# Transformer layer: two gated FFNs around attention and a gated recurrent mixer

A Trainium2 kernel in Tile, and a series of changes to it. Each change is traced through the code, then its result is given.

The layer runs a gated feed-forward block, a mixer over two sequence halves (attention and a gated recurrence, merged by gates), and a second feed-forward block. A weight product takes three float32r matmuls per `k`, in `mm3` or written out: operands are split into a rounded high part and a remainder. `Weights` streams weight units in a fixed plan through two `wraw`, four `whi` and four `wlo` slots: DMA, a high-part copy and a vector subtraction. In `mix`, queued generators supply projections while attention and recurrence code is issued, and `bg` holds norms that `pump()` advances one yield at a time. Large activations share the single-buffer tags `s0`, `s1` and `s2`, and Tile orders accesses by the order in which the code issues them.

## The inputs

The reference program's inputs, by name, type and shape:

~~~text
x: float32 [1, 1024, 1024]
ffn1_norm: float32 [1, 1024]
ffn1_w_gate: float32 [1, 1024, 2816]
ffn1_w_up: float32 [1, 1024, 2816]
ffn1_w_down: float32 [1, 2816, 1024]
mix_norm: float32 [1, 1024]
w_in: float32 [1, 1024, 6672]
b_in: float32 [1, 6672]
attn_sinks: float32 [1, 16]
mlstm_conv: float32 [1, 4, 1024]
mlstm_head_norm: float32 [1, 8, 128]
w_proj_attn: float32 [1, 1024, 1024]
w_proj_mlstm: float32 [1, 1024, 1024]
w_out: float32 [1, 1024, 1024]
ffn2_norm: float32 [1, 1024]
ffn2_w_gate: float32 [1, 1024, 2816]
ffn2_w_up: float32 [1, 1024, 2816]
ffn2_w_down: float32 [1, 2816, 1024]
final_norm: float32 [1024]
~~~

## The kernel

This version passes the check below. Parts that the changes do not touch are left out, as marked.

~~~python
from contextlib import ExitStack
import numpy as np
import concourse.bacc as bacc
import concourse.bass as bass
import concourse.tile as tile
from concourse import mybir
from concourse._compat import with_exitstack
from concourse.bass_utils import run_bass_kernel_spmd
F32 = mybir.dt.float32
R32 = mybir.dt.float32r
AF = mybir.ActivationFunctionType
OP = mybir.AluOpType
AX = mybir.AxisListType
PSUM = bass.MemoryType.PSUM
D = 1024
KT = D // 128
S = 1024
HS = S // 2
FT = 2816 // 128
GROUPS = (6, 6, 5, 5)
UNIT = D
EPS = 1e-6
NEG = -1e30
NF = 42
AV_K = (slice(0, 3), slice(3, 6), slice(6, 8))
ATT_US = 1.5
GATE_US = 5.2
LM_US = 2.6
G1_FILL = (range(0, 1), range(1, 3), range(3, 5), range(5, 8))
ATT_FILL = (range(0, 6), range(6, 8))
T_AQ, T_AK, T_MQ, T_MK, T_MO, T_G = 0, 8, 10, 14, 18, 26
class Weights:
    def __init__(self, nc, pool):
        self.nc, self.pool = nc, pool
        self.plan, self.raw, self.parts = [], {}, {}
        self.loaded = self.split = self.whole = self.next = 0
        self.pool_copies = False
    def load_to(self, n):
        while self.loaded < min(n, len(self.plan)):
            key, src = self.plan[self.loaded]
            a, b = src.shape[1:]
            raw = self.pool.tile([128, UNIT], F32, name="wraw", bufs=2)
            v = raw[:, :a * b].rearrange("p (a b) -> p a b", b=b)
            self.nc.sync.dma_start(v, src)
            self.raw[self.loaded] = v
            self.loaded += 1
    def hi_to(self, n):
        n = min(n, len(self.plan))
        self.load_to(n)
        while self.split < n:
            v = self.raw.pop(self.split)
            a, b = v.shape[1:]
            hi = self.pool.tile([128, UNIT], R32, name="whi", bufs=4)
            hv = hi[:, :a * b].rearrange("p (a b) -> p a b", b=b)
            if self.pool_copies:
                self.nc.gpsimd.tensor_copy(hv, v)
            else:
                self.nc.scalar.activation(hv, v, AF.Copy)
            self.parts[self.split] = (hv, v)
            self.split += 1
    def split_to(self, n):
        n = min(n, len(self.plan))
        self.hi_to(n)
        while self.whole < n:
            hv, v = self.parts[self.whole]
            a, b = v.shape[1:]
            lo = self.pool.tile([128, UNIT], R32, name="wlo", bufs=4)
            lv = lo[:, :a * b].rearrange("p (a b) -> p a b", b=b)
            self.nc.vector.tensor_sub(lv, v, hv.bitcast(F32))
            self.parts[self.whole] = (hv, lv)
            self.whole += 1
            self.load_to(self.whole + 2)
    def mid(self):
        self.split_to(self.split)
    def get(self, key, ahead=2):
        i = self.next
        assert self.plan[i][0] == key, (self.plan[i][0], key)
        self.next += 1
        self.split_to(i + ahead)
        self.hi_to(i + 1 + ahead)
        return self.parts.pop(i)
@with_exitstack
def layer(ctx, tc, I, out):
    nc = tc.nc
    ctx.enter_context(tc.manual_schedule())
    consts = ctx.enter_context(tc.tile_pool(name="consts", bufs=1))
    slots = ctx.enter_context(tc.tile_pool(name="slots", bufs=1))
    wpool = ctx.enter_context(tc.tile_pool(name="wpool", bufs=1))
    dram = ctx.enter_context(tc.tile_pool(name="dram", bufs=1, space=bass.MemoryType.DRAM))
    W = Weights(nc, wpool)
    def plan_ffn(n):
        gu, dn = I[f"gu{n}"], I[f"dn{n}"]
        f0 = 0
        for g, G in enumerate(GROUPS):
            for f in range(f0, f0 + G):
                for w in range(2):
                    W.plan.append(((n, "gu", f, w), gu[f, :, w]))
            for r in range(2 if g == len(GROUPS) - 1 else 1):
                for d in range(KT):
                    W.plan.append(((n, "dn", g, d), dn[d, :, f0:f0 + G]))
            f0 += G
    def plan_tile(t):
        W.plan.append((("in", t), I["win"][t]))
    def plan_mv(t):
        for k in range(2):
            W.plan.append((("mv", t, k), I["wmv"][t, k]))
# ... lines 107 to 134 left out
    def const(name, shape, dt=F32):
        return consts.tile(shape, dt, name=name)
    gains = const("gains", [128, 4, KT])
    nc.scalar.dma_start(gains, I["gains"])
    mean = const("mean", [128, 2])
    nc.vector.memset(mean, 1.0 / D)
# ... lines 141 to 143 left out
    iot = slots.tile([128, 16 * HS], F32, name="s2")
    iot, iot2 = iot[:, :256], iot[:, 256:512]
    nc.gpsimd.iota(iot, pattern=[[1, 256]], base=0, channel_multiplier=-1, allow_small_or_imprecise_dtypes=True)
    nc.vector.tensor_scalar(ident, iot[:, :128], 0.0, None, op0=OP.is_equal)
    xd = dram.tile([2, 128, KT, HS], F32, name="xd")
    def late_consts():
        def cc(name, shape, dt=F32):
            return const(name, [128] + shape, dt)
        binf = cc("binf", [NF])
        nc.scalar.dma_start(binf, I["binf"])
        bav = cc("bav", [272])
        nc.scalar.dma_start(bav, bass.AP(tensor=I["bav"].tensor, offset=I["bav"].offset, ap=[[0, 128], [1, 272]]))
        sink = cc("sink", [16])
        nc.scalar.dma_start(sink, bass.AP(tensor=I["sinks"].tensor, offset=I["sinks"].offset, ap=[[0, 128], [1, 16]]))
        conv = cc("conv", [8, 4])
        nc.scalar.dma_start(conv, I["conv"])
        hgain = cc("hgain", [8])
        nc.scalar.dma_start(hgain, I["hgain"])
        bhalf = cc("bhalf", [NF])
        nc.vector.tensor_scalar(bhalf, binf, 0.5, None, op0=OP.mult)
        identr = cc("identr", [128], R32)
        amask = cc("amask", [2, 256])
        lmask = cc("lmask", [128], R32)
        selr = cc("selr", [8], R32)
        self_ = cc("self", [8])
        j0, j1 = iot, iot2
        nc.vector.tensor_copy(identr, ident)
        nc.vector.tensor_scalar(lmask, j0[:, :128], 0.0, NEG, op0=OP.is_lt, op1=OP.mult)
        nc.vector.tensor_scalar(j1, j0, 0.0, None, op0=OP.is_gt)
        nc.vector.scalar_tensor_tensor(j1, j0, 128.0, j1, op0=OP.is_le, op1=OP.mult)
        nc.vector.tensor_scalar(amask[:, 0], j1, -1.0, -NEG, op0=OP.add, op1=OP.mult)
        nc.vector.tensor_copy(amask[:, 1], amask[:, 0])
        nc.vector.memset(amask[:, 1, :128], NEG)
        nc.vector.tensor_copy(self_, ident[:, 0:8])
        for q in range(1, 4):
            nc.vector.tensor_add(self_, self_, ident[:, 32 * q:32 * q + 8])
        nc.vector.tensor_copy(selr, self_)
        psel = cc("psel", [4, 2, 64], R32)
        nc.vector.tensor_copy(psel, self_.rearrange("p (t s) -> p t s", s=2)[:, :, :, None].to_broadcast([128, 4, 2, 64]))
        gmask = cc("gmask", [4])
        gsel = cc("gsel", [8])
        gselT = cc("gselT", [4, 8])
        nc.vector.tensor_reduce(gmask, ident[:, :32].rearrange("p (c h) -> p c h", c=4), axis=AX.X, op=OP.add)
        nc.vector.tensor_add(gsel, ident[:, 0:8], ident[:, 8:16])
        for q in range(2, 4):
            nc.vector.tensor_add(gsel, gsel, ident[:, 8 * q:8 * q + 8])
        nc.vector.tensor_copy(gselT, ident[:, None, 0:8].to_broadcast([128, 4, 8]))
        kh = dram.tile([128, 4, 2, 128], F32, name="kh")
        vh = dram.tile([128, 4, 128], F32, name="vh")
        return binf, bav, sink, conv, hgain, bhalf, identr, amask, lmask, selr, psel, gmask, gsel, gselT, kh, vh
    def nbufs(p):
        return 2 if p in two else 4
    two = []
    bg = []
    def pump():
        for g in list(bg):
            try:
                next(g)
            except StopIteration:
                bg.remove(g)
    def drain():
        while bg:
            pump()
    def stats(pool, acc, x, first):
        sq = pool.tile([128, HS], F32, name="nsq", bufs=nbufs(pool))
        nc.scalar.activation(acc if first else sq, x, AF.Square)
        if not first:
            nc.vector.tensor_add(acc, acc, sq)
    def rstd_of(pool, psum, acc):
        ps = psum.tile([128, 4, 2], F32, name="mm")
        for b in range(4):
            nc.tensor.matmul(ps[:, b], acc[:, 128 * b:128 * b + 128], mean, start=True, stop=True)
        v = pool.tile([128, 4], F32, name="nv", bufs=1)
        nc.vector.tensor_scalar(v, ps[:, :, 0], EPS, None, op0=OP.add)
        nc.gpsimd.tensor_tensor(v, v, mhalf[:, :4], op=OP.pow)
        yield
        ps = psum.tile([128, HS], F32, name="mm")
        for b in range(4):
            nc.tensor.transpose(ps[:, 128 * b:128 * b + 128], v[:, b:b + 1].to_broadcast([128, 128]), ident)
        r = pool.tile([128, HS], F32, name="nr", bufs=1)
        nc.scalar.activation(r, ps, AF.Copy)
        yield r
    def norm(pool, psum, xs, which, H, acc=None):
        if acc is None:
            acc = pool.tile([128, HS], F32, name="nacc", bufs=2)
            for k in range(KT):
                stats(pool, acc, xs(k), k == 0)
                if k % 2:
                    yield
        for r in rstd_of(pool, psum, acc):
            yield
        for k in range(KT):
            t = pool.tile([128, HS], F32, name="nsq", bufs=nbufs(pool))
            nc.vector.scalar_tensor_tensor(t, xs(k), gains[:, which, k:k + 1], r, op0=OP.mult, op1=OP.mult)
            nc.scalar.activation(H[:, k, 0], t, AF.Copy)
            nc.vector.tensor_sub(H[:, k, 1], t, H[:, k, 0].bitcast(F32))
            yield
    def slot(i, shape, dt=R32):
        return slots.tile([128] + shape, dt, name=f"s{i}")
    def mm3(ps, hi, lo, xh, xl, first, last):
        nc.tensor.matmul(ps, hi, xh, start=first, stop=False)
        nc.tensor.matmul(ps, hi, xl, start=False, stop=False)
        nc.tensor.matmul(ps, lo, xh, start=False, stop=last)
    def ffn(n, pool, psum, X, H, done):
        gs0 = 0
        for g, G in enumerate(GROUPS):
            ga = slot(2 if n == 1 else 1, [4, 2, S])
            gb = pool.tile([128, 2, 2, S], R32, name="gb", bufs=1)
            def gv(i):
                return ga[:, i] if i < 4 else gb[:, i - 4]
            for i in range(G):
                f = gs0 + i
                pp = {}
                wt = [W.get((n, "gu", f, 0))]
                if g == 0 and i == 0:
                    wt.append(W.get((n, "gu", f, 1)))
                    order = [(0, 0), (1, 0), (0, 1), (1, 1)]
                else:
                    order = [(0, 0), (0, 1), (1, 0), (1, 1)]
                for w, h in order:
                    if w == len(wt):
                        wt.append(W.get((n, "gu", f, 1)))
                    hi, lo = wt[w]
                    ps = psum.tile([128, HS], F32, name="mm")
                    for k in range(KT):
                        mm3(ps, hi[:, k], lo[:, k], H[h][:, k, 0], H[h][:, k, 1], k == 0, k == KT - 1)
                    W.mid()
                    pp[w, h] = ps
                    if w == 0:
                        t = pool.tile([128, HS], F32, name="nsq", bufs=4)
                        nc.scalar.activation(t, ps, AF.Tanh, scale=0.5)
                        nc.vector.scalar_tensor_tensor(t, t, 1.0, ps, op0=OP.add, op1=OP.mult)
                        pp["t", h] = t
                    else:
                        t = pp["t", h]
                        o = gv(i)[:, :, h * HS:(h + 1) * HS]
                        nc.vector.tensor_mul(t, t, ps)
                        nc.scalar.activation(o[:, 0], t, AF.Copy)
                        nc.vector.tensor_sub(o[:, 1], t, o[:, 0].bitcast(F32))
                    pump()
            last = g == len(GROUPS) - 1
            for halves in (((0,), (1,)) if last else ((0, 1),)):
                for d in range(KT):
                    hi, lo = W.get((n, "dn", g, d))
                    ps = {h: psum.tile([128, HS], F32, name="mm") for h in halves}
                    def go(i, h):
                        x = gv(i)[:, :, h * HS:(h + 1) * HS]
                        mm3(ps[h], hi[:, i], lo[:, i], x[:, 0], x[:, 1], i == 0, i == G - 1)
                    for h in halves:
                        for i in range(G - 1):
                            go(i, h)
                    W.mid()
                    for h in halves:
                        go(G - 1, h)
                        x = X[:, d, h * HS:(h + 1) * HS]
                        nc.vector.scalar_tensor_tensor(x, ps[h], 0.25, x, op0=OP.mult, op1=OP.add)
                        if last:
                            done(d, h)
                    pump()
                    if last:
                        pump()
            gs0 += G
    with ExitStack() as c1:
        pool = c1.enter_context(tc.tile_pool(name="ffn1", bufs=1, reuse_waits="tile"))
        psum = c1.enter_context(tc.tile_pool(name="ps1", bufs=8, space=PSUM, reuse_waits="tile"))
        X = pool.tile([128, KT, S], F32, name="X")
        def xs(h):
            return lambda k: X[:, k, h * HS:(h + 1) * HS]
        for k in range(KT):
            nc.sync.dma_start(X[:, k, :HS], I["x"][0, :, k])
        W.load_to(2)
        for k in range(KT):
            nc.sync.dma_start(X[:, k, HS:], I["x"][1, :, k])
        H = [slot(0, [KT, 2, HS]), slot(1, [KT, 2, HS])]
        for h in range(2):
            for _ in norm(pool, psum, xs(h), 0, H[h]):
                pass
            if h == 0:
                W.split_to(2)
        Hm = []
        def done1(d, h):
            nc.sync.dma_start(xd[h, :, d], X[:, d, h * HS:(h + 1) * HS])
            if h == 0:
                if d == 0:
                    Hm.append(slot(0, [KT, 2, HS]))
                    Hm.append(pool.tile([128, HS], F32, name="nacc", bufs=2))
                stats(pool, Hm[1], X[:, d, :HS], d == 0)
                if d == KT - 1:
                    bg.append(norm(pool, psum, xs(0), 1, Hm[0], acc=Hm[1]))
        (binf, bav, sink, conv, hgain, bhalf, identr, amask, lmask, selr, psel, gmask, gsel, gselT, kh,
         vh) = late_consts()
        ffn(1, pool, psum, X, H, done1)
        drain()
        Hcur = Hm[0]
    c2 = ExitStack()
    pool = c2.enter_context(tc.tile_pool(name="mix", bufs=1, reuse_waits="tile"))
    psum = c2.enter_context(tc.tile_pool(name="psm", bufs=3, space=PSUM, reuse_waits="tile"))
    def mc(name, shape, dt=F32):
        return pool.tile([128] + shape, dt, name=name)
    m0 = pool.tile([128, KT, HS], F32, name="m0", bufs=1)
    hist = mc("hist", [8, 3])
    nc.gpsimd.memset(hist, 0.0)
    C = mc("C", [4, 2, 130])
    nc.gpsimd.memset(C, 0.0)
    GR = mc("GR", [HS], R32)
    nc.gpsimd.memset(GR.bitcast(F32), 0.0)
    mst = mc("mst", [1])
    nc.gpsimd.memset(mst[:8], 0.0)
    cols = mc("cols", [3, 4, 8])
    decc = mc("decc", [4, 4])
    def gemm(key, src, ev):
        hi, lo = W.get(key)
        ps = psum.tile([128, HS], F32, name="mm")
        for k in range(KT):
            mm3(ps, hi[:, k], lo[:, k], src[:, k, 0], src[:, k, 1], k == 0, k == KT - 1)
            if k == 3:
                W.mid()
                yield 2.6
        later = ev(ps)
        yield 2.6
        if later:
            deferred.append(later)
    deferred = []
    def mix(hf, sH, sO, sQ, H, m0):
        queue = []
        state = {"cur": None, "debt": 0.0}
        def step():
            if state["cur"] is None:
                if not queue:
                    return None
                key, g = queue.pop(0)
                state["cur"] = (key, g)
            try:
                t = next(state["cur"][1])
                while t and deferred:
                    deferred.pop(0)()
                pump()
                return t
            except StopIteration:
                done.add(state["cur"][0])
                state["cur"] = None
                return 0.0
        done = set()
        def fill(us):
            state["debt"] += us
            while state["debt"] > 0:
                t = step()
                if t is None:
                    state["debt"] = 0.0
                    return
                state["debt"] -= t
        def ensure(*keys):
            for key in keys:
                while key not in done:
                    assert step() is not None, key
            while deferred:
                deferred.pop(0)()
        def add(key, g):
            queue.append((key, g))
        def ev_k(p):
            def ev(ps):
                b = binf[:, T_AK + p:T_AK + p + 1]
                for s in range(2):
                    r = slice(64 * s, 64 * s + 64)
                    for o in (s, 1 - s):
                        ro = slice(64 * o, 64 * o + 64)
                        nc.scalar.activation(K[ro, s, 0, 128:], ps[r], AF.Identity, bias=b[r])
                    for o in range(2):
                        ro = slice(64 * o, 64 * o + 64)
                        nc.vector.scalar_tensor_tensor(K[ro, s, 1, 128:], ps[r], b[r],
                                                       K[r, s, 0, 128:].bitcast(F32),
                                                       op0=OP.add, op1=OP.subtract)
                if hf == 0:
                    nc.sync.dma_start(kh[:, 2 * p:2 * p + 2], K[:, :, :, HS:].bitcast(F32))
            return ev
        def ev_q(j):
            def ev(ps):
                b = binf[:, j:j + 1]
                for s in range(2):
                    r = slice(64 * s, 64 * s + 64)
                    ro = slice(64 * (1 - s), 64 * (1 - s) + 64)
                    nc.scalar.activation(QS[r, s, j % 4], ps[r], AF.Identity, bias=b[r])
                    nc.vector.scalar_tensor_tensor(QS[ro, s, j % 4], ps[r], b[r], QS[r, s, j % 4].bitcast(F32),
                                                   op0=OP.add, op1=OP.subtract)
            return ev
        def ev_tanh(t, dst):
            def ev(ps):
                nc.scalar.activation(dst, ps, AF.Tanh, bias=bhalf[:, t:t + 1], scale=0.5)
            return ev
        def av_task():
            parts = [W.get(("av", k), ahead=2 if k < 2 else 1) for k in range(3)]
            for b in range(4):
                ps = psum.tile([128, 272], F32, name="mm")
                for k in range(KT):
                    hi, lo = parts[k // 3]
                    hi, lo = hi[:, k % 3], lo[:, k % 3]
                    x = H[:, k, :, 128 * b:128 * b + 128]
                    nc.tensor.matmul(ps, x[:, 0], hi, start=k == 0, stop=False)
                    nc.tensor.matmul(ps, x[:, 1], hi, start=False, stop=False)
                    nc.tensor.matmul(ps, x[:, 0], lo, start=False, stop=k == KT - 1)
                z = zt[:, b]
                nc.vector.tensor_add(z, ps, bav)
                v = z[:, :256].rearrange("p (u d) -> p u d", d=64)
                o = VS[:, 1 + b]
                nc.scalar.activation(o[:, :, :64], v, AF.Copy)
                nc.vector.tensor_sub(o[:, :, 64:], v, o[:, :, :64].bitcast(F32))
                nc.vector.tensor_copy(zz[:, :, b], z[:, 256:].rearrange("p (g h) -> p g h", g=2))
                W.mid()
                yield 2.8
        def mv_task(t, V):
            bmv = pool.tile([128, 256], F32, name="bmv", bufs=1)
            nc.sync.dma_start(bmv, bass.AP(tensor=I["bmv"].tensor, offset=I["bmv"].offset + 256 * t,
                                           ap=[[0, 128], [1, 256]]))
            parts = [W.get(("mv", t, k)) for k in range(2)]
            nc.gpsimd.memset(V[:, :, :, 128:], 1.0)
            for b in range(4):
                ps = psum.tile([128, 256], F32, name="mm")
                for k in range(KT):
                    hi, lo = parts[k // 4]
                    hi, lo = hi[:, k % 4], lo[:, k % 4]
                    x = H[:, k, :, 128 * b:128 * b + 128]
                    nc.tensor.matmul(ps, x[:, 0], hi, start=k == 0, stop=False)
                    nc.tensor.matmul(ps, x[:, 1], hi, start=False, stop=False)
                    nc.tensor.matmul(ps, x[:, 0], lo, start=False, stop=k == KT - 1)
                nc.vector.tensor_add(V[:, b, :, :128], ps.rearrange("p (h v) -> p h v", v=128),
                                     bmv.rearrange("p (h v) -> p h v", v=128))
                W.mid()
                yield 2.6
        def ev_conv(kind, t, dst):
            tile_ = (T_MQ if kind == 0 else T_MK) + t
            w = conv[:, 4 * kind + t]
            hs = hist[:, 4 * kind + t]
            def ev(ps):
                z = pool.tile([128, 3 + HS], F32, name="zb", bufs=1)
                nc.gpsimd.tensor_copy(z[:, :3], hs)
                nc.scalar.activation(z[:, 3:], ps, AF.Identity, bias=binf[:, tile_:tile_ + 1])
                nc.vector.tensor_scalar(dst, z[:, 0:HS], w[:, 0:1], None, op0=OP.mult)
                for j in range(1, 4):
                    nc.vector.scalar_tensor_tensor(dst, z[:, j:j + HS], w[:, j:j + 1], dst, op0=OP.mult, op1=OP.add)
                nc.gpsimd.tensor_copy(hs, z[:, HS:])
                def later():
                    th = z[:, :HS]
                    nc.scalar.activation(th, dst, AF.Tanh, scale=0.5)
                    nc.vector.scalar_tensor_tensor(dst, th, 1.0, dst, op0=OP.add, op1=OP.mult)
                return later
            return ev
        def gating(xp):
            def row(i):
                return sc[:32, 128 * i:128 * i + 128]
            def small(i):
                return sc[:, 14 * 128 + 8 * i:14 * 128 + 8 * i + 8]
            pz = xp.tile([128, 2, 128], F32, name="ag", tag="po")
            for i in range(2):
                nc.tensor.transpose(pz[:32, i], zz[:, i].rearrange("p c h -> p (c h)"), ident)
            ti, tf, u, s, s2, L, a, M, wi, wk, cum, em, nM, t0 = (row(i) for i in range(14))
            yield
            nc.scalar.activation(ti, pz[:32, 0], AF.Tanh, scale=1.0 / 15.0)
            nc.scalar.activation(tf, pz[:32, 1], AF.Tanh, scale=1.0 / 15.0)
            nc.scalar.activation(u, tf, AF.Abs)
            nc.scalar.activation(u, u, AF.Exp, scale=-15.0)
            yield
            nc.vector.tensor_scalar(s, u, 2.0, None, op0=OP.add)
# ... lines 506 to 523 left out
            pr = xp.tile([128, 2, 4], F32, name="ag", tag="po")
# ... lines 525 to 538 left out
            pb = xp.tile([128, 4], F32, name="ag", tag="po")
# ... lines 540 to 550 left out
            pc = xp.tile([128, 3, 4, 8], F32, name="ag", tag="po")
            for i, r in enumerate((a, em, wk)):
                nc.tensor.transpose(pc[:, i].rearrange("p c h -> p (c h)"), r, ident[:32, :32])
            pd = xp.tile([128, 4, 4], F32, name="ag", tag="pt")
# ... lines 555 to 560 left out
            for i, r in enumerate((nM, wi)):
                pg = xp.tile([128, HS], F32, name="ag", tag=("po", "pt")[i])
# ... lines 563 to 570 left out
        def attn_rounds(xp, ap, blocks, gate, Ob):
            st = {}
            def scores(i):
                u, n = blocks[i]
                p, s = divmod(u, 2)
                ps = xp.tile([128, 4, 256], F32, name="sc", tag="sc")
                for j in range(4):
                    q = QS[:, s, j, 128 * n:128 * n + 128]
                    nc.tensor.matmul(ps[:, j], q, K[:, s, 0, 128 * n:128 * n + 256], start=j % 2 == 0, stop=False,
                                     skip_group_check=True)
                    nc.tensor.matmul(ps[:, j], q, K[:, s, 1, 128 * n:128 * n + 256], start=False, stop=j % 2 == 1,
                                     skip_group_check=True)
                st[i] = ps
            def soft(i):
                u, n = blocks[i]
                ps = st[i]
                P = ap.tile([128, 4, 256], F32, name="P", bufs=3)
                mk = amask[:, 1 if (hf == 0 and n == 0) else 0]
                m = ap.tile([128, 4, 4], F32, name="am", bufs=3)
# ... lines 590 to 597 left out
            def expo(i):
                P, m = st[i]
                for j in range(4):
                    nc.scalar.activation(P[:, j], P[:, j], AF.Exp, bias=m[:, 0, j:j + 1], accum_out=m[:, 2, j:j + 1])
                nc.scalar.activation(m[:, 1], m[:, 1], AF.Exp)
            def scale(i):
                P, m = st[i]
                nc.vector.tensor_add(m[:, 2], m[:, 2], m[:, 1])
                nc.vector.reciprocal(m[:, 3], m[:, 2])
                nc.gpsimd.tensor_tensor(P[:, :2], P[:, :2], m[:, 3, :2][:, :, None].to_broadcast([128, 2, 256]),
                                        op=OP.mult)
                for j in range(2, 4):
                    nc.vector.tensor_scalar(P[:, j], P[:, j], m[:, 3, j:j + 1], None, op0=OP.mult)
            def flip(i):
                P, m = st[i]
                pt = xp.tile([128, 2, 4, 128], F32, name="pt", tag="pt")
                for b in range(2):
                    for j in range(4):
                        nc.tensor.transpose(pt[:, b, j], P[:, j, 128 * b:128 * b + 128], ident)
                T = (PTh, ap.tile([128, 2, 4, 128], R32, name="PT", bufs=1))
                st[i] = (pt, T)
            def flip_hi(i):
                pt, T = st[i]
                for b in range(2):
                    nc.scalar.activation(T[0][:, b], pt[:, b], AF.Copy)
            def flip_lo(i):
                pt, T = st[i]
                for b in range(2):
                    nc.vector.tensor_sub(T[1][:, b], pt[:, b], T[0][:, b].bitcast(F32))
                st[i] = T
            def pv(i):
                u, n = blocks[i]
                T = st[i]
                po = xp.tile([128, 4, 128], F32, name="po", tag="po")
                for b in range(2):
                    for x in range(2):
                        nc.tensor.matmul(po, VS[:, n + b, u], T[x][:, b], start=b == 0 and x == 0, stop=b == 1 and x == 1)
                t = ap.tile([128, 4, 128], F32, name="ot", bufs=1)
                st[i] = (po, t)
            def out_a(i):
                po, t = st[i]
                nc.scalar.activation(t[:64], po[64:], AF.Copy)
            def out_b(i):
                po, t = st[i]
                r = slice(64 * (blocks[i][0] % 2), 64 * (blocks[i][0] % 2) + 64)
                nc.vector.tensor_add(t[r], po[:64], t[:64])
            def out_c(i):
                u, n = blocks[i]
                p, s = divmod(u, 2)
                po, t = st.pop(i)
                r = slice(64 * s, 64 * s + 64)
                if not Ob:
                    Ob.append(slot(sO, [KT, 2, HS]))
                o = Ob[0][r, 4 * p:4 * p + 4, :, 128 * n:128 * n + 128]
                nc.gpsimd.tensor_copy(o[:, :, 0], t[r])
                nc.gpsimd.tensor_sub(o[:, :, 1], t[r], o[:, :, 0].bitcast(F32))
            N = len(blocks)
            for i in range(N + 4):
                def at(k, *fs):
                    if 0 <= i - k < N and blocks[i - k] is not None:
                        for f in fs:
                            f(i - k)
# ... lines 660 to 683 left out
        def lm_weights(xp, lp, t):
            q, k, V = lm[t]
            def bank(shape):
                return xp.tile([128] + shape, F32, name="lm", tag="lm")
            Wt = lp.tile([128, 2, 4, 128], F32, name="Wt", bufs=2)
            qw = lp.tile([128, HS], F32, name="qw", bufs=2)
            kw = lp.tile([128, 4, 2, 64], F32, name="kw", bufs=2)
# ... lines 691 to 719 left out
        def lm_state(xp, lp, t):
            q, k, V = lm[t]
            Wt, qw, kw = wts[t]
            def bank(shape):
                return xp.tile([128] + shape, F32, name="lm", tag="lm")
            ensure(("mv", t))
            y = lp.tile([128, 4, 2, 130], F32, name="y", bufs=1)
            den = lp.tile([128, 4, 4, 2], F32, name="den", bufs=1)
            sq = lp.tile([128, HS], F32, name="hr", bufs=1)[:, :128]
# ... lines 729 to 770 left out
            for h in range(2):
# ... lines 772 to 777 left out
                r = lp.tile([128, HS], F32, name="hr", bufs=1)
# ... lines 779 to 784 left out
        def pair_inputs(p):
            if hf:
                nc.gpsimd.dma_start(K[:, :, :, :128], kh[:, 2 * p:2 * p + 2])
            elif p == 0:
                nc.gpsimd.memset(K[:, :, :, :128].bitcast(F32), 0.0)
            add(("ak", p), gemm(("in", T_AK + p), H, ev_k(p)))
            for j in range(4 * p, 4 * p + 4):
                add(("aq", j), gemm(("in", T_AQ + j), H, ev_q(j)))
            for j in ATT_FILL[p]:
                add(("g0", j), gemm(("in", T_G + j), H, ev_tanh(T_G + j, m0[:, j])))
        lm = {}
        def add_qkv(t, p):
            q = p.tile([128, HS], F32, name="lq", bufs=1)
            k = p.tile([128, HS], F32, name="lk", bufs=1)
            V = p.tile([128, 4, 2, 130], F32, name="lv", bufs=1)
            add(("mq", t), gemm(("in", T_MQ + t), H, ev_conv(0, t, q)))
            add(("mk", t), gemm(("in", T_MK + t), H, ev_conv(1, t, k)))
            add(("mv", t), mv_task(t, V))
            lm[t] = (q, k, V)
        with ExitStack() as ca:
            xp = ca.enter_context(tc.tile_pool(name=f"psa{hf}", bufs=1, space=PSUM, reuse_waits="tile"))
            ap = ca.enter_context(tc.tile_pool(name=f"att{hf}", bufs=1, reuse_waits="tile"))
            VS = ap.tile([128, 5, 4, 128], R32, name="VS", bufs=1)
# ... lines 808 to 812 left out
            else:
                nc.gpsimd.memset(VS[:, 0].bitcast(F32), 0.0)
            add("av", av_task())
            sq_ = slot(sQ, [16 * HS])
            QS = sq_[:, :8 * HS].rearrange("p (s j t) -> p s j t", s=2, j=4)
            PTh = sq_[:, 8 * HS + 4 * 640:8 * HS + 4 * 640 + 1024].rearrange("p (b j q) -> p b j q", b=2, j=4)
            K = sq_[:, 8 * HS:8 * HS + 4 * 640].rearrange("p (s i t) -> p s i t", s=2, i=2)
            pair_inputs(0)
            ensure("av")
            if hf == 0:
                nc.sync.dma_start(vh, VS[:, 4].bitcast(F32))
            gate = gating(xp)
            for _ in range(5):
                next(gate)
                fill(GATE_US)
            ensure(("aq", 3))
            Ob = []
            bl = [[(2 * p + s, n) for n in range(4) for s in range(2)] for p in range(2)]
            W.pool_copies = False
            attn_rounds(xp, ap, bl[0] + [None] * 4 + bl[1], gate, Ob)
            W.pool_copies = False
            O = Ob[0]
        ensure(*[("g0", j) for j in range(8)])
        def ev_pa(d):
            def ev(ps):
                nc.vector.scalar_tensor_tensor(m0[:, d], m0[:, d], 1.0, ps, op0=OP.add, op1=OP.mult)
            return ev
        for d in range(KT):
            add(("pa", d), gemm(("pa", d), O, ev_pa(d)))
        HM = slot(sQ, [KT, 2, HS])
        with ExitStack() as cl:
            xp = cl.enter_context(tc.tile_pool(name=f"psl{hf}", bufs=5, space=PSUM, reuse_waits="tile"))
            lp = cl.enter_context(tc.tile_pool(name=f"lst{hf}", bufs=1, reuse_waits="tile"))
            mg = []
            def alloc_mg():
                mg.append(slot(sO, [16, HS], F32))
                yield 0.0
            add("mg", alloc_mg())
            wts = {}
            def run(*gens):
                gens = list(gens)
                while gens:
                    for g in list(gens):
                        try:
                            next(g)
                        except StopIteration:
                            gens.remove(g)
                    fill(LM_US)
            def add_mo(t):
                for hd in (2 * t, 2 * t + 1):
                    add(("mo", hd), gemm(("in", T_MO + hd), H,
                                         lambda ps, hd=hd: ev_tanh(T_MO + hd, mg[0][:, hd])(ps)))
# ... lines 865 to 878 left out
        MG = slot(sH, [KT, 2, HS])
        def ev_pm(d):
            def ev(ps):
                t = mg[0][:, 8 + d]
                nc.vector.scalar_tensor_tensor(t, t, 1.0, ps, op0=OP.add, op1=OP.mult)
                nc.vector.scalar_tensor_tensor(t, t, 0.5, m0[:, d], op0=OP.mult, op1=OP.add)
                nc.scalar.activation(MG[:, d, 0], t, AF.Copy)
                nc.vector.tensor_sub(MG[:, d, 1], t, MG[:, d, 0].bitcast(F32))
            return ev
# ... lines 888 to 891 left out
    MG = mix(0, 0, 1, 2, Hcur, m0)
    with ExitStack() as c3:
        op = c3.enter_context(tc.tile_pool(name="res", bufs=1, reuse_waits="tile"))
        two.append(op)
        xb = pool.tile([128, KT, HS], F32, name="m0", bufs=1)
# ... lines 897 to 901 left out
        def xload(d):
            if d < KT:
                xr[d] = op.tile([128, HS], F32, name="xr", bufs=2)
                nc.sync.dma_start(xr[d], xd[0, :, d])
        def ev_res(d):
            def ev(ps):
                nc.vector.scalar_tensor_tensor(xr[d], ps, 0.5, xr[d], op0=OP.mult, op1=OP.add)
                nc.sync.dma_start(xd[0, :, d], xr[d])
            return ev
# ... lines 911 to 916 left out
    m0 = pool.tile([128, KT, HS], F32, name="m0", bufs=1)
    MG = mix(1, 1, 0, 2, Hcur, m0)
    c2.close()
    pool = ctx.enter_context(tc.tile_pool(name="ffn2", bufs=1, reuse_waits="tile"))
    psum = ctx.enter_context(tc.tile_pool(name="ps2", bufs=8, space=PSUM, reuse_waits="tile"))
    X = pool.tile([128, KT, S], F32, name="X")
    for k in range(KT):
        nc.sync.dma_start(X[:, k, HS:], xd[1, :, k])
        nc.sync.dma_start(X[:, k, :HS], xd[0, :, k])
    def xs2(h):
        return lambda k: X[:, k, h * HS:(h + 1) * HS]
    H = [slot(0, [KT, 2, HS]), slot(2, [KT, 2, HS])]
    bg.append(norm(pool, psum, xs2(0), 2, H[0]))
    for d in range(KT):
        hi, lo = W.get(("wo", d))
        ps = psum.tile([128, HS], F32, name="mm")
        for k in range(KT):
            mm3(ps, hi[:, k], lo[:, k], MG[:, k, 0], MG[:, k, 1], k == 0, k == KT - 1)
            if k % 4 == 3:
                W.mid()
                pump()
        x = X[:, d, HS:]
        nc.vector.scalar_tensor_tensor(x, ps, 0.5, x, op0=OP.mult, op1=OP.add)
    drain()
    for _ in norm(pool, psum, xs2(1), 2, H[1]):
        pass
    fa = {}
    def final(h):
        for r in rstd_of(pool, psum, fa[h]):
            yield
        for k in range(KT):
            x = X[:, k, h * HS:(h + 1) * HS]
            nc.vector.scalar_tensor_tensor(x, x, gains[:, 3, k:k + 1], r, op0=OP.mult, op1=OP.mult)
            nc.sync.dma_start(out[h, :, k], x)
            yield
    def done2(d, h):
        if d == 0:
            fa[h] = pool.tile([128, HS], F32, name="nacc", bufs=2)
        stats(pool, fa[h], X[:, d, h * HS:(h + 1) * HS], d == 0)
        if d == KT - 1:
            bg.append(final(h))
    ffn(2, pool, psum, X, H, done2)
    drain()
def _lay_out(i):
    c = np.ascontiguousarray
# ... lines 962 to 968 left out
    def per_part(v):
        return c(v.reshape(-1, 128).T)
    r["gains"] = c(np.stack([per_part(v) for v in (i["ffn1_norm"][0], i["mix_norm"][0], i["ffn2_norm"][0],
                                                   i["final_norm"])], 1))
# ... lines 973 to 991 left out
def kernel(**inputs):
    arrays = _lay_out({n: np.asarray(v) for n, v in inputs.items()})
    nc = bacc.Bacc("TRN2", target_bir_lowering=False, num_devices=1)
    I = {n: nc.dram_tensor(n, a.shape, mybir.dt.from_np(a.dtype), kind="ExternalInput").ap() for n, a in arrays.items()}
    out = nc.dram_tensor("out_0_dram", (2, 128, KT, HS), F32, kind="ExternalOutput").ap()
    with tile.TileContext(nc) as tc:
        layer(tc, I, out)
    r = run_bass_kernel_spmd(nc, [arrays], core_ids=[0])
    y = np.asarray(r.results[0]["out_0_dram"])
    return np.ascontiguousarray(y.transpose(2, 1, 0, 3).reshape(D, S).T.reshape(1, S, D))
~~~

## The check

Each version is built for the chip and then run in the instruction-level simulator with its race detector on. The run must end, and the outputs must be finite and agree with the reference within bounds. A version can fail by a data race (a PSUM bank conflict among them), a semaphore race, a deadlock, NaN or inf, wrong values, a read of memory that it has not written, or a refusal by the build. The simulator fills memory that was never written with NaN and refuses most reads of bytes that still belong to an earlier tile. Tile gives a tile its slot at its first write; tiles of one tag take their slots in the order in which the code first writes them, while other ready work may be reordered; a deadlock over slots is found when the kernel is built.

## Change 1, to the kernel above

~~~diff
--- before.py
+++ after.py
@@ -69,15 +69,13 @@
             self.nc.vector.tensor_sub(lv, v, hv.bitcast(F32))
             self.parts[self.whole] = (hv, lv)
             self.whole += 1
-            self.load_to(self.whole + 2)
-    def mid(self):
-        self.split_to(self.split)
     def get(self, key, ahead=2):
         i = self.next
         assert self.plan[i][0] == key, (self.plan[i][0], key)
         self.next += 1
         self.split_to(i + ahead)
         self.hi_to(i + 1 + ahead)
+        self.load_to(i + 2 + ahead)
         return self.parts.pop(i)
 @with_exitstack
 def layer(ctx, tc, I, out):
@@ -267,7 +265,6 @@
                     ps = psum.tile([128, HS], F32, name="mm")
                     for k in range(KT):
                         mm3(ps, hi[:, k], lo[:, k], H[h][:, k, 0], H[h][:, k, 1], k == 0, k == KT - 1)
-                    W.mid()
                     pp[w, h] = ps
                     if w == 0:
                         t = pool.tile([128, HS], F32, name="nsq", bufs=4)
@@ -292,7 +289,6 @@
                     for h in halves:
                         for i in range(G - 1):
                             go(i, h)
-                    W.mid()
                     for h in halves:
                         go(G - 1, h)
                         x = X[:, d, h * HS:(h + 1) * HS]
@@ -357,13 +353,9 @@
         for k in range(KT):
             mm3(ps, hi[:, k], lo[:, k], src[:, k, 0], src[:, k, 1], k == 0, k == KT - 1)
             if k == 3:
-                W.mid()
                 yield 2.6
-        later = ev(ps)
+        ev(ps)
         yield 2.6
-        if later:
-            deferred.append(later)
-    deferred = []
     def mix(hf, sH, sO, sQ, H, m0):
         queue = []
         state = {"cur": None, "debt": 0.0}
@@ -375,8 +367,6 @@
                 state["cur"] = (key, g)
             try:
                 t = next(state["cur"][1])
-                while t and deferred:
-                    deferred.pop(0)()
                 pump()
                 return t
             except StopIteration:
@@ -396,8 +386,6 @@
             for key in keys:
                 while key not in done:
                     assert step() is not None, key
-            while deferred:
-                deferred.pop(0)()
         def add(key, g):
             queue.append((key, g))
         def ev_k(p):
@@ -448,7 +436,6 @@
                 nc.scalar.activation(o[:, :, :64], v, AF.Copy)
                 nc.vector.tensor_sub(o[:, :, 64:], v, o[:, :, :64].bitcast(F32))
                 nc.vector.tensor_copy(zz[:, :, b], z[:, 256:].rearrange("p (g h) -> p g h", g=2))
-                W.mid()
                 yield 2.8
         def mv_task(t, V):
             bmv = pool.tile([128, 256], F32, name="bmv", bufs=1)
@@ -467,7 +454,6 @@
                     nc.tensor.matmul(ps, x[:, 0], lo, start=False, stop=k == KT - 1)
                 nc.vector.tensor_add(V[:, b, :, :128], ps.rearrange("p (h v) -> p h v", v=128),
                                      bmv.rearrange("p (h v) -> p h v", v=128))
-                W.mid()
                 yield 2.6
         def ev_conv(kind, t, dst):
             tile_ = (T_MQ if kind == 0 else T_MK) + t
@@ -481,11 +467,9 @@
                 for j in range(1, 4):
                     nc.vector.scalar_tensor_tensor(dst, z[:, j:j + HS], w[:, j:j + 1], dst, op0=OP.mult, op1=OP.add)
                 nc.gpsimd.tensor_copy(hs, z[:, HS:])
-                def later():
-                    th = z[:, :HS]
-                    nc.scalar.activation(th, dst, AF.Tanh, scale=0.5)
-                    nc.vector.scalar_tensor_tensor(dst, th, 1.0, dst, op0=OP.add, op1=OP.mult)
-                return later
+                th = z[:, :HS]
+                nc.scalar.activation(th, dst, AF.Tanh, scale=0.5)
+                nc.vector.scalar_tensor_tensor(dst, th, 1.0, dst, op0=OP.add, op1=OP.mult)
             return ev
         def gating(xp):
             def row(i):
@@ -828,7 +812,7 @@
             ensure(("aq", 3))
             Ob = []
             bl = [[(2 * p + s, n) for n in range(4) for s in range(2)] for p in range(2)]
-            W.pool_copies = False
+            W.pool_copies = True
             attn_rounds(xp, ap, bl[0] + [None] * 4 + bl[1], gate, Ob)
             W.pool_copies = False
             O = Ob[0]
@@ -933,7 +917,6 @@
         for k in range(KT):
             mm3(ps, hi[:, k], lo[:, k], MG[:, k, 0], MG[:, k, 1], k == 0, k == KT - 1)
             if k % 4 == 3:
-                W.mid()
                 pump()
         x = X[:, d, HS:]
         nc.vector.scalar_tensor_tensor(x, ps, 0.5, x, op0=OP.mult, op1=OP.add)
~~~

The change removes `mid` and the `deferred` list, moves look-ahead loading into `get`, runs the `ev_conv` tail at once, and sets `pool_copies` for the attention rounds. Two things are to be checked: whether each `wraw`, `whi` and `wlo` slot is refilled only after its last reader is issued, and whether the tanh written over `z[:, :HS]` leaves every value the taps and `hist` still need.

A default `get` of unit `i` makes `wlo` up to unit `i + 1`, then `whi` up to `i + 2`, then loads up to `i + 3`. Unit `i + 3` takes the `wraw` slot of `i + 1`, whose last reader, `tensor_sub(lv, v, hv.bitcast(F32))`, was issued by `split_to(i + 2)`. Among four `whi` slots, unit `i + 2` replaces `i - 2`, whose matmuls precede this `get`. `av_task` holds `i`, `i + 1` and `i + 2`, and with `ahead=1` on the third `whi` stops at `i + 3`: four units in four slots. `state["cur"]` runs one generator at a time, so the next `get` follows the task. `wlo` never runs further than `whi`, so no slot is refilled early.

`z` has 3 + 512 columns. The four taps read `z[:, j:j + HS]`, and the `hs` copy reads columns 512 to 514. All five are issued above the tanh, which writes columns 0 to 511 from the finished `dst`. Tile holds that write behind the tap reads, and the history columns lie outside it. `pool_copies` only moves an SBUF-to-SBUF copy to GpSimd, and the subtraction still takes the remainder of whatever `hv` holds.

Verdict: it passes the check.

Result: the version passed the check.

## Change 2, to the kernel above

~~~diff
--- before.py
+++ after.py
@@ -232,11 +232,16 @@
                     yield
         for r in rstd_of(pool, psum, acc):
             yield
-        for k in range(KT):
-            t = pool.tile([128, HS], F32, name="nsq", bufs=nbufs(pool))
-            nc.vector.scalar_tensor_tensor(t, xs(k), gains[:, which, k:k + 1], r, op0=OP.mult, op1=OP.mult)
-            nc.scalar.activation(H[:, k, 0], t, AF.Copy)
-            nc.vector.tensor_sub(H[:, k, 1], t, H[:, k, 0].bitcast(F32))
+        prev = None
+        for k in range(KT + 1):
+            if k < KT:
+                t = pool.tile([128, HS], F32, name="nsq", bufs=nbufs(pool))
+                nc.vector.scalar_tensor_tensor(t, xs(k), gains[:, which, k:k + 1], r, op0=OP.mult, op1=OP.mult)
+                nc.scalar.activation(H[:, k, 0], t, AF.Copy)
+            if prev is not None:
+                eng = nc.gpsimd if k % 2 else nc.vector
+                eng.tensor_sub(H[:, k - 1, 1], prev, H[:, k - 1, 0].bitcast(F32))
+            prev = t
             yield
     def slot(i, shape, dt=R32):
         return slots.tile([128] + shape, dt, name=f"s{i}")
@@ -255,20 +260,34 @@
                 f = gs0 + i
                 pp = {}
                 wt = [W.get((n, "gu", f, 0))]
-                if g == 0 and i == 0:
+                order = [(0, 0), (0, 1), (1, 0), (1, 1)]
+                head = g == 0 and i == 0
+                if head:
                     wt.append(W.get((n, "gu", f, 1)))
                     order = [(0, 0), (1, 0), (0, 1), (1, 1)]
-                else:
-                    order = [(0, 0), (0, 1), (1, 0), (1, 1)]
+                    for h in range(2):
+                        for w in range(2):
+                            pp[w, h] = psum.tile([128, HS], F32, name="mm")
+                        for k in range(KT):
+                            for w in range(2):
+                                hi, lo = wt[w]
+                                mm3(pp[w, h], hi[:, k], lo[:, k], H[h][:, k, 0], H[h][:, k, 1], k == 0, k == KT - 1)
+                            pump()
+                            pump()
+                        drain()
+                        if h == 0:
+                            W.mid()
                 for w, h in order:
                     if w == len(wt):
                         wt.append(W.get((n, "gu", f, 1)))
                     hi, lo = wt[w]
-                    ps = psum.tile([128, HS], F32, name="mm")
-                    for k in range(KT):
-                        mm3(ps, hi[:, k], lo[:, k], H[h][:, k, 0], H[h][:, k, 1], k == 0, k == KT - 1)
-                    W.mid()
-                    pp[w, h] = ps
+                    if not head:
+                        ps = psum.tile([128, HS], F32, name="mm")
+                        for k in range(KT):
+                            mm3(ps, hi[:, k], lo[:, k], H[h][:, k, 0], H[h][:, k, 1], k == 0, k == KT - 1)
+                        W.mid()
+                        pp[w, h] = ps
+                    ps = pp[w, h]
                     if w == 0:
                         t = pool.tile([128, HS], F32, name="nsq", bufs=4)
                         nc.scalar.activation(t, ps, AF.Tanh, scale=0.5)
@@ -315,11 +334,13 @@
         for k in range(KT):
             nc.sync.dma_start(X[:, k, HS:], I["x"][1, :, k])
         H = [slot(0, [KT, 2, HS]), slot(1, [KT, 2, HS])]
-        for h in range(2):
-            for _ in norm(pool, psum, xs(h), 0, H[h]):
-                pass
-            if h == 0:
-                W.split_to(2)
+        first = norm(pool, psum, xs(0), 0, H[0])
+        for _ in range(4):
+            next(first)
+        W.split_to(2)
+        for _ in first:
+            pass
+        bg.append(norm(pool, psum, xs(1), 0, H[1]))
         Hm = []
         def done1(d, h):
             nc.sync.dma_start(xd[h, :, d], X[:, d, h * HS:(h + 1) * HS])
@@ -937,9 +958,11 @@
                 pump()
         x = X[:, d, HS:]
         nc.vector.scalar_tensor_tensor(x, ps, 0.5, x, op0=OP.mult, op1=OP.add)
+        if d == 0:
+            acc = pool.tile([128, HS], F32, name="nacc2", bufs=1)
+        stats(pool, acc, x, d == 0)
     drain()
-    for _ in norm(pool, psum, xs2(1), 2, H[1]):
-        pass
+    bg.append(norm(pool, psum, xs2(1), 2, H[1], acc=acc))
     fa = {}
     def final(h):
         for r in rstd_of(pool, psum, fa[h]):
~~~

The change delays each low-part subtraction in `norm` by one step, computes the first `ffn` unit half by half, and runs half-1 norms in `bg`. Two things are to be checked: whether all of `H[1]` is written before the head's half-1 matmuls are issued, and whether the `nsq` tile kept as `prev` still owns its slot when the delayed subtraction reads it.

`first` is run to its end, so `H[0]` is complete, and the norm for `H[1]` waits in `bg`. The head's h = 0 pass reads only `H[0]`, pumps 2 × 8 = 16 times and calls `drain()`, which loops `while bg: pump()`. The h = 1 matmuls come after it, so all nine iterations that write `H[1]` stand ahead of them. `ffn(2)` passes through the same head, and `acc` there has its eighth square before the norm is queued. Four head tiles and two `rstd_of` tiles use six of eight `mm` slots. Each `[128, HS]` F32 tile is one full 2 KiB bank, and the Trainium skill's PSUM page limits a `start` to its own bank, so the two interleaved products do not clear each other.

Iteration k writes its `t`, then subtracts from `prev`, so the norm holds two `nsq` tiles. In the output projection one `stats` tile can fall between two steps; its reader is the next instruction of `stats`. That makes three of four slots. With two buffers, the next `t` is written only after the subtraction that frees `prev`. The tile still owns its slot at the read.

Verdict: it passes the check.

Result: the version passed the check.

## Change 3, on top of change 2

~~~diff
--- before.py
+++ after.py
@@ -146,7 +146,11 @@
     nc.gpsimd.iota(iot, pattern=[[1, 256]], base=0, channel_multiplier=-1, allow_small_or_imprecise_dtypes=True)
     nc.vector.tensor_scalar(ident, iot[:, :128], 0.0, None, op0=OP.is_equal)
     xd = dram.tile([2, 128, KT, HS], F32, name="xd")
-    def late_consts():
+    late = {}
+    def late_consts(pool):
+        t = pool.tile([128, HS], F32, name="nsq", bufs=nbufs(pool))
+        j0, j1 = t[:, :256], t[:, 256:]
+        nc.gpsimd.iota(j0, pattern=[[1, 256]], base=0, channel_multiplier=-1, allow_small_or_imprecise_dtypes=True)
         def cc(name, shape, dt=F32):
             return const(name, [128] + shape, dt)
         binf = cc("binf", [NF])
@@ -166,7 +170,6 @@
         lmask = cc("lmask", [128], R32)
         selr = cc("selr", [8], R32)
         self_ = cc("self", [8])
-        j0, j1 = iot, iot2
         nc.vector.tensor_copy(identr, ident)
         nc.vector.tensor_scalar(lmask, j0[:, :128], 0.0, NEG, op0=OP.is_lt, op1=OP.mult)
         nc.vector.tensor_scalar(j1, j0, 0.0, None, op0=OP.is_gt)
@@ -190,7 +193,7 @@
         nc.vector.tensor_copy(gselT, ident[:, None, 0:8].to_broadcast([128, 4, 8]))
         kh = dram.tile([128, 4, 2, 128], F32, name="kh")
         vh = dram.tile([128, 4, 128], F32, name="vh")
-        return binf, bav, sink, conv, hgain, bhalf, identr, amask, lmask, selr, psel, gmask, gsel, gselT, kh, vh
+        late.update(locals())
     def nbufs(p):
         return 2 if p in two else 4
     two = []
@@ -204,11 +207,11 @@
     def drain():
         while bg:
             pump()
-    def stats(pool, acc, x, first):
+    def stats(pool, acc, x, first, eng=nc.vector):
         sq = pool.tile([128, HS], F32, name="nsq", bufs=nbufs(pool))
         nc.scalar.activation(acc if first else sq, x, AF.Square)
         if not first:
-            nc.vector.tensor_add(acc, acc, sq)
+            eng.tensor_add(acc, acc, sq)
     def rstd_of(pool, psum, acc):
         ps = psum.tile([128, 4, 2], F32, name="mm")
         for b in range(4):
@@ -217,19 +220,20 @@
         nc.vector.tensor_scalar(v, ps[:, :, 0], EPS, None, op0=OP.add)
         nc.gpsimd.tensor_tensor(v, v, mhalf[:, :4], op=OP.pow)
         yield
+        yield
         ps = psum.tile([128, HS], F32, name="mm")
         for b in range(4):
             nc.tensor.transpose(ps[:, 128 * b:128 * b + 128], v[:, b:b + 1].to_broadcast([128, 128]), ident)
         r = pool.tile([128, HS], F32, name="nr", bufs=1)
         nc.scalar.activation(r, ps, AF.Copy)
         yield r
-    def norm(pool, psum, xs, which, H, acc=None):
+    def norm(pool, psum, xs, which, H, acc=None, eng=nc.vector):
         if acc is None:
-            acc = pool.tile([128, HS], F32, name="nacc", bufs=2)
+            acc = pool.tile([128, HS], F32, name="nacc", bufs=nbufs(pool) // 2)
             for k in range(KT):
-                stats(pool, acc, xs(k), k == 0)
-                if k % 2:
-                    yield
+                stats(pool, acc, xs(k), k == 0, eng)
+                yield
+        yield
         for r in rstd_of(pool, psum, acc):
             yield
         prev = None
@@ -275,8 +279,9 @@
                             pump()
                             pump()
                         drain()
-                        if h == 0:
-                            W.mid()
+                        W.mid()
+                if f == 2 and n == 1:
+                    late_consts(pool)
                 for w, h in order:
                     if w == len(wt):
                         wt.append(W.get((n, "gu", f, 1)))
@@ -334,28 +339,34 @@
         for k in range(KT):
             nc.sync.dma_start(X[:, k, HS:], I["x"][1, :, k])
         H = [slot(0, [KT, 2, HS]), slot(1, [KT, 2, HS])]
-        first = norm(pool, psum, xs(0), 0, H[0])
-        for _ in range(4):
+        first, other = norm(pool, psum, xs(0), 0, H[0]), norm(pool, psum, xs(1), 0, H[1], eng=nc.gpsimd)
+        for _ in range(KT + 2):
             next(first)
         W.split_to(2)
+        next(first)
+        next(first)
+        for _ in range(KT):
+            next(other)
+            next(first)
         for _ in first:
             pass
-        bg.append(norm(pool, psum, xs(1), 0, H[1]))
+        bg.append(other)
         Hm = []
         def done1(d, h):
             nc.sync.dma_start(xd[h, :, d], X[:, d, h * HS:(h + 1) * HS])
             if h == 0:
                 if d == 0:
                     Hm.append(slot(0, [KT, 2, HS]))
-                    Hm.append(pool.tile([128, HS], F32, name="nacc", bufs=2))
+                    Hm.append(pool.tile([128, HS], F32, name="nacc", bufs=nbufs(pool) // 2))
                 stats(pool, Hm[1], X[:, d, :HS], d == 0)
                 if d == KT - 1:
                     bg.append(norm(pool, psum, xs(0), 1, Hm[0], acc=Hm[1]))
-        (binf, bav, sink, conv, hgain, bhalf, identr, amask, lmask, selr, psel, gmask, gsel, gselT, kh,
-         vh) = late_consts()
         ffn(1, pool, psum, X, H, done1)
         drain()
         Hcur = Hm[0]
+    (binf, bav, sink, conv, hgain, bhalf, identr, amask, lmask, selr, psel, gmask, gsel, gselT, kh, vh) = (
+        late[n] for n in ("binf", "bav", "sink", "conv", "hgain", "bhalf", "identr", "amask", "lmask", "selr", "psel",
+                          "gmask", "gsel", "gselT", "kh", "vh"))
     c2 = ExitStack()
     pool = c2.enter_context(tc.tile_pool(name="mix", bufs=1, reuse_waits="tile"))
     psum = c2.enter_context(tc.tile_pool(name="psm", bufs=3, space=PSUM, reuse_waits="tile"))
@@ -974,7 +985,7 @@
             yield
     def done2(d, h):
         if d == 0:
-            fa[h] = pool.tile([128, HS], F32, name="nacc", bufs=2)
+            fa[h] = pool.tile([128, HS], F32, name="nacc", bufs=nbufs(pool) // 2)
         stats(pool, fa[h], X[:, d, h * HS:(h + 1) * HS], d == 0)
         if d == KT - 1:
             bg.append(final(h))
~~~

The change moves `late_consts` into `ffn` with an `nsq` scratch tile, interleaves the two opening norms, and adds yields to `norm` and `rstd_of`. Two things are to be checked: whether the interleaved `first` and `other` never hold more `nsq`, `nacc` or `nr` tiles than there are slots, and whether the `late_consts` scratch keeps its slot until its last read and every constant precedes its first use.

`norm` now yields eight times in `stats`, once more, three times in `rstd_of` and nine times in its loop. Twelve `next(first)` calls take `first` through its `r`. The next eight rounds pair one `stats` step of `other` with iterations 0 to 7 of `first`. In such a round `prev`, one `sq` and the new `t` are live: three of four `nsq` slots, and `sq` is read by the next instruction of `stats`. The two accumulators fill both `nacc` slots. The single `nr` slot passes to `other` only from `bg`, after `first` has issued every read of the first `r`. The head's 16 pumps and `drain()` finish `other` before half 1.

`late_consts(pool)` runs once, at `f == 2`, when both `t` tiles of unit 1 have had their last read and `bg` is empty. It issues the `iota` and every read of `j0` and `j1`, ending with `amask[:, 0]`, before the next `nsq` write. The old `iot` is last read by `ident`, ahead of `ga` on `s2`. The constants are used from `mix` on, after `ffn(1)`, and `late` carries every name unpacked there.

Verdict: it passes the check.

Result: the version passed the check.

## Change 4, to the kernel above

~~~diff
--- before.py
+++ after.py
@@ -232,11 +232,16 @@
                     yield
         for r in rstd_of(pool, psum, acc):
             yield
-        for k in range(KT):
-            t = pool.tile([128, HS], F32, name="nsq", bufs=nbufs(pool))
-            nc.vector.scalar_tensor_tensor(t, xs(k), gains[:, which, k:k + 1], r, op0=OP.mult, op1=OP.mult)
-            nc.scalar.activation(H[:, k, 0], t, AF.Copy)
-            nc.vector.tensor_sub(H[:, k, 1], t, H[:, k, 0].bitcast(F32))
+        prev = None
+        for k in range(KT + 1):
+            if k < KT:
+                t = pool.tile([128, HS], F32, name="nsq", bufs=nbufs(pool))
+                nc.vector.scalar_tensor_tensor(t, xs(k), gains[:, which, k:k + 1], r, op0=OP.mult, op1=OP.mult)
+                nc.scalar.activation(H[:, k, 0], t, AF.Copy)
+            if prev is not None:
+                eng = nc.gpsimd if k % 2 else nc.vector
+                eng.tensor_sub(H[:, k - 1, 1], prev, H[:, k - 1, 0].bitcast(F32))
+            prev = t
             yield
     def slot(i, shape, dt=R32):
         return slots.tile([128] + shape, dt, name=f"s{i}")
~~~

The change delays each low-part subtraction in `norm` by one iteration and alternates it between the GpSimd and vector engines. Two things are to be checked: whether the `nsq` tile held in `prev` across a yield keeps its slot until the subtraction reads it, also with two buffers, and whether the extra iteration writes `H[:, KT - 1, 1]` before any matmul reads it.

Iteration k writes a new `nsq` tile, copies it to `H[:, k, 0]`, and only then subtracts from `prev`, the tile of iteration k - 1. Two tiles are live at that point. The next `nsq` write of the loop is in iteration k + 1, after the yield, when the reader of `prev` is already issued. Two slots are thus enough, and a pool outside `two` has four. The `sq` tiles of `stats` are all consumed before the loop starts. While the half-0 mixer norm is pumped in the last `dn` pass, `done1` calls `stats` only for `h == 0`, so no other `nsq` write intervenes there.

The loop runs for k = 0 to 8. At k = 8 no new tile is made, `prev` is the tile of k = 7, and the vector engine writes `H[:, 7, 1]`. The two opening norms and the half-1 norm before `ffn(2)` are exhausted by `for` loops. The norms queued in `bg` at the end of the last group's half-0 `dn` pass and before the output projection are finished by `drain()` ahead of `Hcur = Hm[0]` and `ffn(2)`. The odd-k subtractions on GpSimd touch SBUF tiles only, which that engine may read and write.

Verdict: it passes the check.

Result: the version passed the check.

## Change 5, to the kernel above

~~~diff
--- before.py
+++ after.py
@@ -937,9 +937,11 @@
                 pump()
         x = X[:, d, HS:]
         nc.vector.scalar_tensor_tensor(x, ps, 0.5, x, op0=OP.mult, op1=OP.add)
+        if d == 0:
+            acc = pool.tile([128, HS], F32, name="nacc2", bufs=1)
+        stats(pool, acc, x, d == 0)
     drain()
-    for _ in norm(pool, psum, xs2(1), 2, H[1]):
-        pass
+    bg.append(norm(pool, psum, xs2(1), 2, H[1], acc=acc))
     fa = {}
     def final(h):
         for r in rstd_of(pool, psum, fa[h]):
~~~

The change accumulates half 1's squares in `nacc2` during the output projection and queues that half's norm in `bg` instead of running it to completion before `ffn(2)`. Two things are to be checked: whether every `H[1]` element is written before the first `ffn` unit's half-1 matmuls are issued, and whether `acc` holds all `KT` squares, undisturbed, when `rstd_of` reads it.

`H[1]` is `slot(2, [KT, 2, HS])`, and its only writers are the loop lines of the norm now placed in `bg`. With `acc` given, the first `next` runs `rstd_of` up to its `yield`, the second produces `r`, and the third is the first to write `H[:, 0, 0]`; k = 7 needs the tenth. The first unit of `ffn(2)` uses `order = [(0, 0), (1, 0), (0, 1), (1, 1)]` with one `pump()` after each entry. Two pumps precede entry (0, 1). Its first matmul reads `H[1][:, 0, 0]` when nothing of that tile has been written. Tag `s2` has one buffer, and a tile gets its slot at its first write, so the bytes still belong to an earlier `s2` tile, from `sQ` = 2 in `mix(1, 1, 0, 2, Hcur, m0)`. A chip would multiply those leftovers.

`acc` itself is in order: `nacc2` has one tile, d = 0 writes it, d = 1 to 7 add to it after each `x` update, and `rstd_of` starts only at a pump inside `ffn(2)`. The break is the half-1 read of `H[1]`, which is issued ahead of its first write.

Verdict: it reads memory that it has not written, or goes out of bounds.

Result: the version read memory that it had not written, or went out of bounds.

~~~text
RuntimeError: Attempt to read data for sbuf tensor s2_12996 (id: 1126) accessed memory that's potentially conflicting with
  - s2_10839 (line 242, id: 939)
~~~
